# Branch-phase trip loop of the sync, scalar, vector and tensor programs: hardware `Fori` replaced by Python unrolling

A Trainium2 kernel in raw Bass, reviewed for correctness before it was run.

## The reference

~~~python
import jax, jax.numpy as jnp
from jax import lax
import numpy as np
D_MODEL = 2048
BATCH = 1
SEQ = 256
DEPTH = 1
N_META = 16
BLOCK = 128
PAD = BLOCK - N_META
EPS = 1e-6
NEG = -1e30
FOX_HEADS = 8
FOX_HEAD_DIM = D_MODEL // 16
FOX_WIDTH = FOX_HEADS * FOX_HEAD_DIM
CONV_CH = D_MODEL // 2
CONV_K = 3
GLA_HEADS = 4
GLA_DK = D_MODEL // 16
GLA_DV = D_MODEL // 8
GLA_RANK = 16
GLA_TAU = 16.0
D_FF = D_MODEL * 11 // 4
MLP_CONV_K = 3
SPLIT_SIZES = (FOX_WIDTH, FOX_WIDTH, FOX_WIDTH, FOX_HEADS,
               CONV_CH, CONV_CH, CONV_CH,
               GLA_HEADS * GLA_DK, GLA_HEADS * GLA_DK, GLA_HEADS * GLA_DV, GLA_HEADS * GLA_DV, GLA_RANK,
               D_MODEL, D_MODEL, D_MODEL)
N_IN = sum(SPLIT_SIZES)
SPLIT_POINTS = tuple(sum(SPLIT_SIZES[:i + 1]) for i in range(len(SPLIT_SIZES) - 1))
FOX_F_START = 3 * FOX_WIDTH
kernel_name = 'hybrid_fox_shortconv_gla_block'
def _rmsnorm(x, g):
    xf = x.astype(jnp.float32)
    y = xf * lax.rsqrt(jnp.mean(xf * xf, axis=-1, keepdims=True) + EPS)
    return (y * g.astype(jnp.float32)).astype(x.dtype)
def _causal_dwconv(x, w):
    k_width, ch = w.shape
    return lax.conv_general_dilated(x, w[:, None, :].astype(x.dtype), window_strides=(1,),
                                    padding=[(k_width - 1, 0)],
                                    dimension_numbers=('NWC', 'WIO', 'NWC'),
                                    feature_group_count=ch)
def _to_heads_padded(t, n_heads):
    b, l, w = t.shape
    t = t.reshape(b, l, n_heads, w // n_heads).transpose(0, 2, 1, 3)
    return jnp.pad(t, ((0, 0), (0, 0), (PAD, 0), (0, 0)))
def _from_heads_padded(t):
    b, h, lp, dh = t.shape
    return t[:, :, PAD:].transpose(0, 2, 1, 3).reshape(b, lp - PAD, h * dh)
def _fox_attention(q, k, v, logf):
    bn, nh, lp, dh = q.shape
    nb = lp // BLOCK
    c = jnp.cumsum(logf, axis=-1)
    pos = jnp.arange(lp)
    key_valid = pos >= PAD
    qb = jnp.moveaxis(q.reshape(bn, nh, nb, BLOCK, dh), 2, 0)
    cb = jnp.moveaxis(c.reshape(bn, nh, nb, BLOCK), 2, 0)
    scale = dh ** -0.5
    def one_block(args):
        qi, ci, i = args
        s = jnp.einsum('bhqd,bhkd->bhqk', qi, k, preferred_element_type=jnp.float32) * scale
        s = s + ci[..., None] - c[:, :, None, :]
        qpos = i * BLOCK + jnp.arange(BLOCK)
        mask = (pos[None, :] <= qpos[:, None]) & key_valid[None, :]
        p = jax.nn.softmax(jnp.where(mask, s, NEG), axis=-1)
        return jnp.einsum('bhqk,bhkd->bhqd', p.astype(v.dtype), v)
    out = lax.map(one_block, (qb, cb, jnp.arange(nb)))
    return jnp.moveaxis(out, 0, 2).reshape(bn, nh, lp, dh)
def _gla_chunked(q, k, v, logg):
    bn, nh, lp, dk = q.shape
    dv = v.shape[-1]
    nc = lp // BLOCK
    f32 = jnp.float32
    def to_chunks(t):
        return jnp.moveaxis(t.astype(f32).reshape(bn, nh, nc, BLOCK, t.shape[-1]), 2, 0)
    causal = jnp.tril(jnp.ones((BLOCK, BLOCK), dtype=bool))
    def step(state, inp):
        qc, kc, vc, gc = inp
        b = jnp.cumsum(gc, axis=2)
        diff = b[:, :, :, None, :] - b[:, :, None, :, :]
        decay = jnp.exp(jnp.where(causal[None, None, :, :, None], diff, -jnp.inf))
        att = jnp.einsum('bhtd,bhsd,bhtsd->bhts', qc, kc, decay)
        o = (jnp.einsum('bhts,bhsv->bhtv', att, vc)
             + jnp.einsum('bhtd,bhdv->bhtv', qc * jnp.exp(b), state))
        b_last = b[:, :, -1:, :]
        state = (jnp.exp(b_last[:, :, 0, :])[..., None] * state
                 + jnp.einsum('bhsd,bhsv->bhdv', kc * jnp.exp(b_last - b), vc))
        return state, o
    s0 = jnp.zeros((bn, nh, dk, dv), f32)
    _, o = lax.scan(step, s0, (to_chunks(q), to_chunks(k), to_chunks(v), to_chunks(logg)))
    return jnp.moveaxis(o, 0, 2).reshape(bn, nh, lp, dv)
def setup_inputs(seed: int = 0) -> dict:
    key = jax.random.key(seed)
    ks = jax.random.split(key, 20)
    def nrm(k, shape, scale):
        return jax.random.normal(k, shape, jnp.float32) * scale
    w_in = nrm(ks[3], (DEPTH, D_MODEL, N_IN), D_MODEL ** -0.5)
    w_in = w_in.at[:, :, FOX_F_START:FOX_F_START + FOX_HEADS].multiply(0.1)
    return {
        'x': nrm(ks[0], (BATCH, SEQ, D_MODEL), 1.0),
        'meta_tokens': nrm(ks[1], (N_META, D_MODEL), 1.0),
        'norm1_g': 1.0 + nrm(ks[2], (DEPTH, D_MODEL), 0.1),
        'w_in': w_in,
        'fox_b_f': 3.0 + nrm(ks[4], (DEPTH, FOX_HEADS), 0.1),
        'gate_b': nrm(ks[5], (DEPTH, 3 * D_MODEL), 0.01),
        'conv_w': nrm(ks[6], (DEPTH, CONV_K, CONV_CH), CONV_K ** -0.5),
        'gla_w_g2': nrm(ks[7], (DEPTH, GLA_RANK, GLA_HEADS * GLA_DK), GLA_RANK ** -0.5),
        'gla_b_g': nrm(ks[8], (DEPTH, GLA_HEADS * GLA_DK), 0.1),
        'gla_norm_g': 1.0 + nrm(ks[9], (DEPTH, GLA_HEADS * GLA_DV), 0.1),
        'w_a_o': nrm(ks[10], (DEPTH, FOX_WIDTH, D_MODEL), FOX_WIDTH ** -0.5),
        'w_b_o': nrm(ks[11], (DEPTH, CONV_CH, D_MODEL), CONV_CH ** -0.5),
        'w_c_o': nrm(ks[12], (DEPTH, GLA_HEADS * GLA_DV, D_MODEL), (GLA_HEADS * GLA_DV) ** -0.5),
        'w_o': nrm(ks[13], (DEPTH, D_MODEL, D_MODEL), D_MODEL ** -0.5),
        'norm2_g': 1.0 + nrm(ks[14], (DEPTH, D_MODEL), 0.1),
        'w_up': nrm(ks[15], (DEPTH, D_MODEL, 2 * D_FF), D_MODEL ** -0.5),
        'mlp_conv_w': nrm(ks[16], (DEPTH, MLP_CONV_K, 2 * D_FF), MLP_CONV_K ** -0.5),
        'w_down': nrm(ks[17], (DEPTH, D_FF, D_MODEL), D_FF ** -0.5),
        'final_norm_g': 1.0 + nrm(ks[18], (D_MODEL,), 0.1),
    }
def reference(x, meta_tokens, norm1_g, w_in, fox_b_f, gate_b, conv_w, gla_w_g2, gla_b_g,
              gla_norm_g, w_a_o, w_b_o, w_c_o, w_o, norm2_g, w_up, mlp_conv_w, w_down,
              final_norm_g):
    f32 = jnp.float32
    bn = x.shape[0]
    meta = jnp.broadcast_to(meta_tokens[None].astype(x.dtype), (bn, N_META, D_MODEL))
    h = jnp.concatenate([meta, x], axis=1)
    for l in range(DEPTH):
        xn = _rmsnorm(h, norm1_g[l])
        proj = xn @ w_in[l]
        (qa, ka, va, fa, sc_b, sc_c, sc_h, qc, kc, vc, rc, glr,
         g_a, g_b, g_c) = jnp.split(proj, SPLIT_POINTS, axis=-1)
        logf = jax.nn.log_sigmoid(fa.astype(f32) + fox_b_f[l].astype(f32))
        logf = jnp.pad(logf.transpose(0, 2, 1), ((0, 0), (0, 0), (PAD, 0)))
        oa = _fox_attention(_to_heads_padded(qa, FOX_HEADS), _to_heads_padded(ka, FOX_HEADS),
                            _to_heads_padded(va, FOX_HEADS), logf)
        ya = _from_heads_padded(oa) @ w_a_o[l]
        yb = (sc_b * _causal_dwconv(sc_c * sc_h, conv_w[l])) @ w_b_o[l]
        logg = jax.nn.log_sigmoid((glr @ gla_w_g2[l]).astype(f32) + gla_b_g[l].astype(f32)) / GLA_TAU
        oc = _gla_chunked(_to_heads_padded(qc * (GLA_DK ** -0.5), GLA_HEADS),
                          _to_heads_padded(kc, GLA_HEADS), _to_heads_padded(vc, GLA_HEADS),
                          _to_heads_padded(logg, GLA_HEADS))
        oc = _from_heads_padded(oc).astype(h.dtype)
        oc = _rmsnorm(oc.reshape(oc.shape[0], oc.shape[1], GLA_HEADS, GLA_DV),
                      gla_norm_g[l].reshape(GLA_HEADS, GLA_DV)).reshape(oc.shape)
        yc = (jax.nn.silu(rc) * oc) @ w_c_o[l]
        gbias = gate_b[l]
        mix = (jax.nn.sigmoid(g_a + gbias[:D_MODEL]) * ya
               + jax.nn.sigmoid(g_b + gbias[D_MODEL:2 * D_MODEL]) * yb
               + jax.nn.sigmoid(g_c + gbias[2 * D_MODEL:]) * yc)
        h = h + mix @ w_o[l]
        u = _causal_dwconv(_rmsnorm(h, norm2_g[l]) @ w_up[l], mlp_conv_w[l])
        u_gate, u_up = jnp.split(u, 2, axis=-1)
        h = h + (jax.nn.silu(u_gate) * u_up) @ w_down[l]
    return _rmsnorm(h, final_norm_g)[:, N_META:]
_drawn_inputs = setup_inputs
def setup_inputs(seed=0):
    import zlib
    import numpy as np
    out = dict(_drawn_inputs(seed))
    spreads = {}
    factors = {'fox_b_f': 50.656, 'gate_b': 24.155, 'gla_b_g': 4.522}
    for name, (base, spread) in spreads.items():
        noise = np.random.default_rng([zlib.crc32(name.encode()), seed]).standard_normal(out[name].shape)
        drawn = base * np.exp(spread * noise) if base else spread * noise
        out[name] = __import__('jax').numpy.asarray(drawn.astype(out[name].dtype))
    for name, factor in factors.items():
        out[name] = (out[name] * factor).astype(out[name].dtype)
    return out
~~~

## The kernel before

This version passed the check below.

Parts that the change does not touch are left out, as marked.

~~~python
from contextlib import ExitStack
import concourse.bass as bass
from concourse import mybir
ALU = mybir.AluOpType
ACT = mybir.ActivationFunctionType
F32 = mybir.dt.float32
F32R = mybir.dt.float32r
AX_X = mybir.AxisListType.X
P = 128
EPS = 1e-6
NEG = -1e30
SLOTS = 4
LOOK = 3
KJ = 4
COLS = 256
YP = 4
class Phase:
    def __init__(self, prev, trips, segments):
        self.trips, self.n = trips, sum(segments)
        self.base = prev.base + prev.trips * prev.n if prev else SLOTS
        self.land0 = [prev.land0[s] + prev.trips * prev.uses[s] for s in range(SLOTS)] if prev else [0] * SLOTS
        last = min(segments[-1], prev.segments[-1]) if prev else SLOTS
# ... lines 23 to 39 left out
def hybrid_layer(nc, x, meta_tokens, norm1_g, w_in, fox_b_f, gate_b, conv_w, gla_w_g2, gla_b_g,
                 gla_norm_g, w_a_o, w_b_o, w_c_o, w_o, norm2_g, w_up, mlp_conv_w, w_down,
                 final_norm_g, out):
    _, SEQ, D = x.shape
    META = meta_tokens.shape[0]
    T = META + SEQ
    KT = D // P
    FH = fox_b_f.shape[1]
    CONV_K, CH = conv_w.shape[1:]
    FW = w_a_o.shape[1]
    RANK, GK = gla_w_g2.shape[1:]
    GH = GK // P
    GV = w_c_o.shape[1]
    DFF = w_down.shape[1]
    FT = DFF // P
    BKT = FW // P
    Q0 = META - (CONV_K - 1)
    NQ = T - Q0
    QM = META - Q0
    C0 = Q0 - (CONV_K - 1)
    NC = T - C0
    SB = 8
    LEVELS = (64, 32, 16, 8)
    LV = len(LEVELS)
    NA, NB = 3 * P + META, 4 * P
    NSB = T // SB
    DV = GV // GH
    assert META == 2 * SB and SEQ == 2 * P and FW == CH == GV == 8 * P and DV == 2 * P and CONV_K == 3
    FOX_Q = 0
    FOX_K = FOX_Q + FW
    FOX_V = FOX_K + FW
    FOX_F = FOX_V + FW
    SC_B = FOX_F + FH
    SC_C = SC_B + CH
    SC_H = SC_C + CH
    GLA_Q = SC_H + CH
    GLA_K = GLA_Q + GK
    GLA_V = GLA_K + GK
    GLA_R = GLA_V + GV
    GLA_LR = GLA_R + GV
    GATES = GLA_LR + RANK
    SM_LR, SM_N = 32, 48
    BR = Phase(None, GH, [4] * 9)
    GT = Phase(BR, D // COLS, [4, 4, 4, 3, 3])
    WO = Phase(GT, D // COLS // 2, [4, 4])
    UP = Phase(WO, DFF // COLS, [4, 4])
    DN = Phase(UP, D // COLS // 2, [4, 4, 3, 4, 4, 3])
    BR_SET, BR_PER = (1, 1), (4, 4)
    GT_SET = tuple(BR_SET[s] + BR.trips * BR_PER[s] for s in range(2))
    WO_SET = tuple(GT_SET[s] + GT.trips * 3 for s in range(2))
    UP_SET = tuple(WO_SET[s] + WO.trips for s in range(2))
    DN_SET = tuple(UP_SET[s] + UP.trips for s in range(2))
    with ExitStack() as ctx:
        def sem(name):
            return ctx.enter_context(nc.semaphore(name))
        keep = ExitStack()
        def sb(name, shape, dt=F32, scope=None):
            return (scope or keep).enter_context(nc.sbuf_tensor(name, shape, dt))
        ps = ctx.enter_context(nc.psum_tensor("ps", [P, 8, 512], F32))
        AUX = [ps[:, 4 + b, :] for b in range(4)]
# ... lines 100 to 109 left out
        NPAR = BG + GH
# ... lines 111 to 179 left out
        NTRI = NSB * (SB * (SB + 1) // 2)
# ... lines 181 to 257 left out
        gate_conv, gate_silu, act_full, act_hi, act_lo = (sem(n) for n in ("gate_conv", "gate_silu", "act_full", "act_hi_ok", "act_lo_ok"))
        h3_scaled, h3_squared, yt_ps, yt_copied = (sem(n) for n in ("h3_scaled", "h3_squared", "yt_ps", "yt_copied"))
        sums_done, fst_ps, fst_inv, fst_root, y_scaled, y_out = (sem(n) for n in ("sums_done", "fst_ps", "fst_inv", "fst_root", "y_scaled", "y_out"))
        def panel(buf, s):
            return buf[:, s, :].rearrange("p (j n) -> p j n", j=KJ)
        def tiles(buf, s, j, n):
            return buf[:, s, j * COLS + n * P:j * COLS + (n + 1) * P]
        tri_at = [NSB * sum(SB - u for u in range(r)) for r in range(SB)]
        def tri_r(r):
            return tri[:, tri_at[r]:tri_at[r] + NSB * (SB - r)].rearrange("p (i t) -> p i t", i=NSB)
        def subs(row):
            return row.rearrange("p (i t) -> p i t", t=SB)
        def chunks(row):
            return row[:, META:T].rearrange("p (c t) -> p c t", c=2)
        wi = w_in[0]
        block = ctx.enter_context(nc.Block())
        @block.sync
        def _(sp):
            sp.dma_start(prow[0:KT, 0, :], norm1_g[0].rearrange("(a b) -> a b", b=P)).then_inc(g1_in, 16)
            sp.dma_start(xa[:], meta_tokens).then_inc(g1_in, 16)
            for c in range(4):
                cols = slice(c * KJ * P, (c + 1) * KJ * P)
                sp.dma_start(xb[:, :, cols], x[0, :, cols].rearrange("(b p) n -> p b n", p=P)).then_inc(x_in[c], 16)
            sp.wait_ge(narrow_zero, 1)
            nwk = nw[:, 0:KT * SM_N].rearrange("p (k n) -> p k n", n=SM_N)
            sp.dma_start(nwk[:, :, 0:FH], wi[:, FOX_F:FOX_F + FH].rearrange("(k p) n -> p k n", p=P)).then_inc(narrow_in, 16)
            sp.dma_start(nwk[:, :, SM_LR:SM_LR + RANK],
                         wi[:, GLA_LR:GLA_LR + RANK].rearrange("(k p) n -> p k n", p=P)).then_inc(narrow_in, 16)
            sp.dma_start(wg2[:], gla_w_g2[0]).then_inc(small_in, 16)
            sp.dma_start(bf[:], fox_b_f[0].rearrange("(a b) -> a b", b=1)).then_inc(small_in, 16)
            for at, src, rows in ((N2, norm2_g[0], KT), (NF, final_norm_g, KT),
                                  (GB, gate_b[0], 3 * KT), (GN, gla_norm_g[0], 8), (BG, gla_b_g[0], GH)):
                sp.dma_start(prow[at:at + rows, 0, :], src.rearrange("(a b) -> a b", b=P)).then_inc(par_in, 16)
            sp.dma_start(prow[0:CONV_K * CH // P, 1, :], conv_w[0].rearrange("k (a b) -> (k a) b", b=P)).then_inc(par_in, 16)
            for k in range(CONV_K):
                sp.dma_start(prow[0:2 * FT, 2 + k, :], mlp_conv_w[0, k].rearrange("(a b) -> a b", b=P)).then_inc(par_in, 16)
            def load(ph, i, q, w, k0, col):
                sp.wait_ge(lo_ready, ph.before(i, q))
                if k0 == 0:
                    sp.sem_inc(sp_turn, 1)
                s = ph.slot(q)
                parts = 2 if q < SLOTS else 1
                kts = KJ // parts
                for j in range(0, KJ, kts):
                    sp.dma_start(panel(raw, s)[:, j:j + kts, :],
                                 w[(k0 + j) * P:(k0 + j + kts) * P, bass.ds(col, COLS)].rearrange("(j p) n -> p j n", p=P)
                                 ).then_inc(landed[s], 16)
            with sp.Fori(0, BR.trips) as i:
                for q in range(4):
                    sp.wait_ge(lo_ready, BR.before(i, q))
                    s = BR.slot(q)
                    for n, col in enumerate((GLA_Q, GLA_K)):
                        sp.dma_start(panel(raw, s)[:, :, n * P:(n + 1) * P],
                                     wi[q * KJ * P:(q + 1) * KJ * P, bass.ds(i * P + col, P)]
                                     .rearrange("(j p) n -> p j n", p=P)).then_inc(landed[s], 16)
                for p_, col in enumerate((GLA_V, FOX_V, FOX_K, FOX_Q, GLA_R, SC_C, SC_H, SC_B)):
                    for q in range(4):
                        load(BR, i, 4 * (p_ + 1) + q, wi, q * KJ, i * COLS + col)
            with sp.Fori(0, GT.trips) as i:
                for g in range(3):
                    for q in range(4):
                        load(GT, i, 4 * g + q, wi, q * KJ, i * COLS + (GATES + g * D))
                for g, w in enumerate((w_a_o, w_b_o, w_c_o)):
                    for q in range(2):
                        load(GT, i, 12 + 2 * g + q, w[0], q * KJ, i * COLS)
            with sp.Fori(0, WO.trips) as i:
                for q in range(8):
                    load(WO, i, q, w_o[0], (q % 4) * KJ, i * (2 * COLS) + (q // 4) * COLS)
            with sp.Fori(0, UP.trips) as i:
                for q in range(8):
                    load(UP, i, q, w_up[0], (q % 4) * KJ, i * COLS + (q // 4) * DFF)
            with sp.Fori(0, DN.trips) as i:
                for q in range(22):
                    load(DN, i, q, w_down[0], (q % 11) * KJ, i * (2 * COLS) + (q // 11) * COLS)
            for h in range(YP):
                for b in range(2):
                    sp.wait_ge(y_scaled, 2 * h + b + 1)
                    sp.dma_start(out[0, b * P:(b + 1) * P, h * (D // YP):(h + 1) * (D // YP)],
                                 ybuf[:, b, h * (D // YP):(h + 1) * (D // YP)]).then_inc(y_out, 16)
            sp.wait_ge(y_out, 2 * YP * 16)
        @block.gpsimd
        def _(pool):
            nc.gpsimd.memset(ident[:], 0.0).then_inc(const_set, 1)
            pool.wait_ge(const_set, 1)
            nc.gpsimd.affine_select(out=ident[:], in_=ident[:], compare_op=ALU.not_equal, fill=1.0, base=0,
                                    pattern=[[-1, P]], channel_multiplier=1).then_inc(const_set, 1)
            nc.gpsimd.memset(nw[:], 0.0).then_inc(narrow_zero, 1)
            nc.gpsimd.memset(ones[:], 1.0).then_inc(const_set, 1)
            for pair in range(1, KT // 2 - 2):
                pool.wait_ge(xt_squared, pair + 1)
                if pair > 1:
                    pool.wait_ge(xsq_sum, pair - 1)
                nc.gpsimd.tensor_tensor(sq1[:, 0], sq1[:, 0], sq1[:, 1 + pair % 2], ALU.add).then_inc(xsq_sum, 1)
            pool.wait_ge(rs1_ready, 1)
            pool.wait_ge(set_free[1], 1)
# ... lines 353 to 379 left out
        def _(act):
# ... lines 381 to 388 left out
            act.wait_ge(g1_ps, 1)
            nc.scalar.copy(g1[:], ps[:, 2, 0:KT]).then_inc(g1_ok, 1)
            act.wait_ge(g1_ok, 1)
            def square_input(pair):
                act.wait_ge(xt_copied, pair + 1)
                if pair in (3, 4, 5):
                    act.wait_ge(xsq_sum, pair - 2)
                buf = 0 if pair == 0 else 1 + pair % 2 if pair < 6 else pair - 3
                nc.scalar.activation(sq1[:, buf], hT[:, 2 * pair:2 * pair + 2, :], ACT.Square).then_inc(xt_squared, 1)
            def round_input(pair):
                for kt in (2 * pair, 2 * pair + 1):
                    ins = nc.scalar.activation(xh[:, kt, :], hT[:, kt, :], ACT.Copy, scale=g1[:, kt:kt + 1])
                ins.then_inc(xg_hi, 1)
            for pair in range(KT // 2 - 1):
                square_input(pair)
                if pair == KT // 2 - 2:
                    square_input(pair + 1)
                round_input(pair)
                if pair == 3:
                    act.wait_ge(narrow_in, 32)
                    nc.scalar.copy(nw_h[:], nw[:]).then_inc(narrow_hi, 1)
            round_input(KT // 2 - 1)
            for q in range(LOOK):
                round_panel(BR, 0, q)
            act.wait_ge(par_t, 1)
            nc.scalar.copy(par[:, N2:], ps[:, 2, N2:NPAR])
            nc.scalar.copy(cvw[:].rearrange("p k a -> p (k a)"), ps[:, 2, P:P + CONV_K * CH // P])
            nc.scalar.copy(mcw[:].rearrange("p k a -> p (k a)"), ps[:, 3, 0:CONV_K * 2 * FT]).then_inc(set_free[1], 1)
            act.wait_ge(stat_inv, 1)
            nc.scalar.activation(rstd[:], rinv[:], ACT.Sqrt).then_inc(stat_root, 1)
            act.wait_ge(f_scaled, 1)
            act.wait_ge(small_in, 32)
            nc.scalar.activation(flog, fsc, ACT.Abs, bias=bf[:, 0:1]).then_inc(f_abs, 1)
            act.wait_ge(f_abs, 1)
            nc.scalar.activation(flog, flog, ACT.Exp, scale=-1.0).then_inc(z_exp, 1)
            for n, (g0, g1_) in enumerate(((0, 1), (1, GH))):
                act.wait_ge(z_min, g1_)
                for g in range(g0, g1_):
                    ins = nc.scalar.activation(lall[:, g, :], AUX[g][:, 0:T], ACT.Abs, bias=par[:, BG + g:BG + g + 1])
                ins.then_inc(z_abs, 1)
                act.wait_ge(z_abs, n + 1)
                nc.scalar.activation(lall[:, g0:g1_, :], lall[:, g0:g1_, :], ACT.Exp, scale=-1.0).then_inc(z_exp, 1)
            act.wait_ge(z_exp, 2)
            nc.scalar.activation(lall[:, 0:1, :], lall[:, 0:1, :], ACT.Ln, bias=ones[:, 0:1]).then_inc(z_log, 1)
            nc.scalar.activation(flog, flog, ACT.Ln, bias=ones[0:FH, 0:1]).then_inc(f_log, 1)
            act.wait_ge(z_exp, 3)
            nc.scalar.activation(lall[:, 1:GH, :], lall[:, 1:GH, :], ACT.Ln, bias=ones[:, 0:1]).then_inc(z_log, 1)
            with act.Fori(0, BR.trips) as i:
                for q in range(BR.n):
                    round_panel(BR, i, q + LOOK)
                    if q == 0:
                        act.wait_ge(b_ready, i + 1)
                        nc.scalar.activation(bh[:], ball[:, bass.ds(i, 1), :].rearrange("p a t -> p (a t)"),
                                             ACT.Copy, scale=1.0 / 16).then_inc(bh_ready, 1)
                        act.wait_ge(bh_ready, i + 1)
                        nc.scalar.activation(eb[:], bh[:], ACT.Exp).then_inc(eb_ready, 1)
                    if q == 3:
                        act.wait_ge(tri_sub, i + 1)
                        nc.scalar.activation(tri[:], tri[:], ACT.Exp).then_inc(tri_exp, 1)
                    if q == 4:
                        act.wait_ge(off_sub, i + 1)
                        nc.scalar.activation(ql[:, :, META:T], ql[:, :, META:T], ACT.Abs)
                        nc.scalar.activation(ql[:, LV - 1, 0:META], ql[:, LV - 1, 0:META], ACT.Abs).then_inc(off_abs, 1)
                        nc.scalar.activation(kd[:], kd[:], ACT.Exp, scale=-1.0)
                        act.wait_ge(off_abs, i + 1)
                        nc.scalar.activation(ql[:, :, META:T], ql[:, :, META:T], ACT.Exp, scale=-1.0)
                        nc.scalar.activation(ql[:, LV - 1, 0:META], ql[:, LV - 1, 0:META], ACT.Exp, scale=-1.0).then_inc(off_exp, 1)
                    if q == 8:
                        act.wait_ge(kd_ps, i + 1)
                        nc.scalar.copy(kdtok0[:], AUX[0][0:META, 0:P])
                        nc.scalar.copy(kdtok[:], AUX[0][:, P:2 * P]).then_inc(kdtok_ready, 1)
                    if q == 11:
                        act.wait_ge(gv_ps, i + 1)
                        nc.scalar.copy(gvt[:].rearrange("p c v -> p (c v)"), AUX[2][:, 0:2 * DV])
                        nc.scalar.copy(gvt0[:], AUX[3][0:META, 0:DV]).then_inc(gvt_ready, 1)
                    if q == 13:
                        act.wait_ge(st0_ps, i + 1)
                        nc.scalar.copy(state[:, 0, :], AUX[3][:, 0:DV]).then_inc(st0_ready, 1)
                    if q == 15:
                        act.wait_ge(go_ps, i + 1)
                        nc.scalar.activation(osq[:], ps[:, 5:8:2, Q0:T], ACT.Square)
                        for e in range(2):
                            ins = nc.scalar.activation(on[:, e, :], AUX[1 + 2 * e][:, Q0:T], ACT.Copy,
                                                       scale=par[:, bass.ds(i * 2 + (GN + e), 1)])
                        ins.then_inc(go_copied, 1)
                    if q == 17:
                        act.wait_ge(vt_ps, i + 1)
                        nc.scalar.copy(vtok[:].rearrange("p c h d -> p (c h d)"), AUX[2])
                        nc.scalar.copy(vtok0[:].rearrange("p h d -> p (h d)"), AUX[1][0:META, 0:2 * P]).then_inc(vtok_ready, 1)
                    if q == 19:
                        act.wait_ge(gstat_inv, i + 1)
                        nc.scalar.activation(rstd[:, 0:NQ], rinv[:, 0:NQ], ACT.Sqrt).then_inc(gstat_root, 1)
                    if q == 21:
                        act.wait_ge(ctok_ps, i + 1)
                        nc.scalar.copy(ctok[:].rearrange("p b h -> p (b h)"), AUX[2][:, 0:2 * FH])
# ... lines 484 to 504 left out
                    if q == 30:
                        act.wait_ge(pv_ps, i * 2 + 2)
                        nc.scalar.copy(bo_h[:, 0, bass.ds(i * 2, 2), :], ps[:, 5:8:2, Q0:T]).then_inc(oa_hi, 1)
                    if q == BR.n - 1:
                        act.wait_ge(ob_full, i + 1)
                        nc.scalar.copy(bo_h[:, 1, bass.ds(i * 2, 2), :], cy).then_inc(ob_hi, 1)
            nc.scalar.activation(warm[:], ones[:, 0:1], ACT.Sigmoid)
            with act.Fori(0, GT.trips) as i:
                for q in range(GT.n):
                    round_panel(GT, i, q + LOOK)
# ... lines 515 to 521 left out
                    if q == GT.n - 1:
                        act.wait_ge(mix_full, i + 1)
                        nc.scalar.copy(mix_h[:, bass.ds(i * 2, 2), :], mixf[:]).then_inc(mix_hi, 1)
            with act.Fori(0, WO.trips) as i:
                for q in range(WO.n):
                    round_panel(WO, i, q + LOOK)
# ... lines 528 to 548 left out
            up_trip(0, True)
            with act.Fori(1, UP.trips) as i:
                up_trip(i, False)
            def down_trip(i, last):
                for q in range(DN.n):
# ... lines 554 to 557 left out
                    if q % 11 == 10:
# ... lines 559 to 564 left out
                        ins.then_inc(h3_scaled, 1)
            with act.Fori(0, DN.trips - 1) as i:
                down_trip(i, False)
            down_trip(DN.trips - 1, True)
# ... lines 569 to 571 left out
        def _(dve):
# ... lines 573 to 627 left out
            split_input(7)
            split_panel(BR, 0, 0)
            dve.wait_ge(stat_ps, 1)
            link(nc.vector.tensor_scalar(var[:], ps[:, 1, 0:T], 1.0 / D, EPS, ALU.mult, ALU.add))
            linked(0)
            nc.vector.reciprocal(rinv[:], var[:]).then_inc(stat_inv, 1)
            dve.wait_ge(stat_root, 1)
            link(nc.vector.tensor_tensor(newt[:], rstd[:], rstd[:], ALU.mult))
            linked(0)
            link(nc.vector.scalar_tensor_tensor(out=newt[:], in0=newt[:], scalar=-0.5, in1=var[:], op0=ALU.mult, op1=ALU.mult))
            linked(0)
            nc.vector.scalar_tensor_tensor(out=rs1[:], in0=newt[:], scalar=1.5, in1=rstd[:],
                                           op0=ALU.add, op1=ALU.mult).then_inc(rs1_ready, 1)
            dve.wait_ge(rs1_ready, 1)
            dve.wait_ge(narrow_ps, 1)
            nc.vector.tensor_tensor(fsc, ps[0:FH, 0, 0:T], rs1[0:FH, :], ALU.mult).then_inc(f_scaled, 1)
            nc.vector.tensor_tensor(glr, ps[SM_LR:SM_LR + RANK, 0, 0:T], rs1[SM_LR:SM_LR + RANK, :],
                                    ALU.mult).then_inc(set_free[0], 1)
            dve.wait_ge(small_in, 32)
            dve.wait_ge(f_scaled, 1)
            link(nc.vector.tensor_scalar(fmin, fsc, bf[:, 0:1], 0.0, ALU.add, ALU.min))
            dve.wait_ge(set_free[1], 1)
            for g in range(GH):
                dve.wait_ge(z_ps, g + 1)
                nc.vector.tensor_scalar(zall[:, g, :], AUX[g][:, 0:T], par[:, BG + g:BG + g + 1], 0.0, ALU.add, ALU.min).then_inc(z_min, 1)
            split_panel(BR, 0, 1)
            nc.vector.memset(psum_row[:], 1.0)
            nc.vector.memset(gqk[:, 0, 0:Q0], 0.0)
            link(nc.vector.memset(every[:], 0.0))
            linked(0)
            link(nc.vector.memset(subs(every[:])[:, :, 0:1], 1.0))
            split_panel(BR, 0, 2)
            def sum_gates(g):
                for a, b in ((0, META), (META, META + P), (META + P, T)):
                    ins = nc.vector.tensor_tensor_scan(ball[:, g, a:b], zall[:, g, a:b], lall[:, g, a:b], 0.0, ALU.add, ALU.subtract)
                ins.then_inc(b_ready, 1)
            dve.wait_ge(z_min, GH)
            dve.wait_ge(z_log, 1)
            sum_gates(0)
            dve.wait_ge(f_log, 1)
            nc.vector.tensor_tensor_scan(crow[:], fmin, flog, 0.0, ALU.add, ALU.subtract).then_inc(c_ready, 1)
            dve.wait_ge(z_log, 2)
            for g in range(1, GH):
                sum_gates(g)
            dve.wait_ge(c_ready, 1)
            dve.wait_ge(mask_step, 21)
            dve.wait_ge(b_ready, GH)
            straight_done()
            with dve.Fori(0, BR.trips) as i:
                trip(27)
                for q in range(BR.n):
                    split_panel(BR, i, q + LOOK)
                    bs, q16, k16 = subs(bh[:]), subs(gqk[:, 0, :]), subs(gqk[:, 1, :])
                    if q == 0:
                        dve.wait_ge(bh_ready, i + 1)
                    if q == 14:
                        dve.wait_ge(st1_ready, i + 1)
                        link(nc.vector.memset(cst[:].bitcast(F32), 0.0))
                        for h in range(2):
                            ins = nc.vector.tensor_scalar(cneg[:, h, :], crow[:], ident[0:FH, bass.ds(i * 2 + h, 1)], -1.0,
                                                          ALU.mult, ALU.mult)
                        link(ins)
                        linked(i)
                        link(nc.vector.tensor_copy(cst[0:FH], cneg[:]))
                        linked(i)
                        nc.vector.tensor_tensor(cst[32:32 + FH], cneg[:], cst[0:FH].bitcast(F32), ALU.subtract).then_inc(cneg_ready, 1)
                    if q < 3:
                        for r in ((0, 1), (2, 3, 4), (5, 6, 7))[q]:
                            ins = nc.vector.tensor_tensor(tri_r(r), bs[:, :, r:SB], bs[:, :, r:r + 1].broadcast_to([P, NSB, SB - r]),
                                                          ALU.subtract)
                        if q == 2:
                            ins.then_inc(tri_sub, 1)
                    if q == 3:
                        for n, level in enumerate(LEVELS):
                            a = 0 if level == META // 2 else META
                            own = bh[:, a:T].rearrange("p (i t) -> p i t", t=2 * level)
                            nc.vector.tensor_tensor(ql[:, n, a:T].rearrange("p (i t) -> p i t", t=2 * level), own,
                                                    own[:, :, level - 1:level].broadcast_to([P, (T - a) // (2 * level), 2 * level]),
                                                    ALU.subtract)
                        nc.vector.tensor_scalar(kd[:, 0:META], bh[:, 0:META], bh[:, META - 1:META], None, ALU.subtract)
                        nc.vector.tensor_scalar(kd[:, META:META + P], bh[:, META:META + P], bh[:, META + P - 1:META + P], None,
                                                ALU.subtract).then_inc(off_sub, 1)
                    if q == 5:
                        dve.wait_ge(set_free[0], i * BR_PER[0] + (BR_SET[0] + 1))
                        dve.wait_ge(off_exp, i + 1)
                        nc.vector.tensor_tensor(kd[:], kd[:], gqk[:, 1, 0:META + P], ALU.mult).then_inc(kd_ready, 1)
                        last8 = ql[:, LV - 1, 0:META]
                        for n, dst in ((1, kl), (0, ql)):
                            ins = nc.vector.tensor_tensor(dst[:, LV - 1, 0:META], last8, gqk[:, n, 0:META], ALU.mult)
                            if n:
                                link(ins)
                            ins = nc.vector.tensor_tensor(dst[:, :, META:T], ql[:, :, META:T],
                                                          gqk[:, n, META:T].unsqueeze(1).broadcast_to([P, LV, 2 * P]), ALU.mult)
                            if n:
                                link(ins)
                                linked(i)
# ... lines 724 to 775 left out
                    if q in (21, 22):
                        h = q - 21
                        S = AUX[1 + 2 * h]
# ... lines 779 to 840 left out
                    if q == 3:
                        pair_done(BR, i, q)
                        nc.vector.tensor_tensor(gqk[:, 1, :], ps[:, 1, 0:T], rs1[:], ALU.mult)
                        nc.vector.scalar_tensor_tensor(out=gqk[:, 0, Q0:T], in0=ps[:, 0, Q0:T], scalar=float(P) ** -0.5, in1=rs1[:, Q0:T],
                                                       op0=ALU.mult, op1=ALU.mult).then_inc(set_free[0], 1)
                    if q == 19:
                        pair_done(BR, i, q)
                        nc.vector.scalar_tensor_tensor(out=fq[:, :, Q0:T], in0=pset(0, NQ), scalar=float(P) ** -0.5,
                                                       in1=rs1[:, Q0:T].unsqueeze(1).broadcast_to([P, 2, NQ]),
                                                       op0=ALU.mult, op1=ALU.mult).then_inc(set_free[0], 1)
                    if q in (7, 11, 15, 23, 27, 31):
                        dst, a, n = {7: (gv[:], 0, T), 11: (fv[:], 0, T), 15: (fk[:], 0, T), 23: (gr, Q0, NQ),
                                     27: (cc, C0, NC), 31: (ch, C0, NC)}[q]
                        evacuate(dst, BR, i, q, (q // 4) % 2, n, a)
                    if q == BR.n - 1:
                        pair_done(BR, i, q)
                        nc.vector.tensor_tensor(cy, cy, pset(2, NQ), ALU.mult).then_inc(ob_full, 1)
                        dve.wait_ge(ob_hi, i + 1)
                        nc.vector.tensor_tensor(bo_l[:, 1, bass.ds(i * 2, 2), :], cy,
                                                bo_h[:, 1, bass.ds(i * 2, 2), :].bitcast(F32), ALU.subtract).then_inc(bo_lo, 1)
                trips_done(BR.trips)
            with dve.Fori(0, GT.trips) as i:
                trip(1)
                for q in range(GT.n):
# ... lines 865 to 892 left out
            straight_done()
            with dve.Fori(0, WO.trips) as i:
                for q in range(WO.n):
                    split_panel(WO, i, q + LOOK)
# ... lines 897 to 957 left out
            up_trip(0, True)
            with dve.Fori(1, UP.trips) as i:
                up_trip(i, False)
            trips_done(UP.trips)
# ... lines 962 to 992 left out
            down_trip(0, True, False)
            with dve.Fori(1, DN.trips - 1) as i:
                down_trip(i, False, False)
            trips_done(DN.trips - 1)
# ... lines 997 to 1020 left out
        def _(pe):
# ... lines 1022 to 1133 left out
                    for c in range(2):
                        tok = slice(META + c * P, META + (c + 1) * P)
                        nc.tensor.matmul(o[:, tok], gvt[:, c, cols], att[:, tok], start=True, stop=False)
                        ins = nc.tensor.matmul(o[:, tok], state[:, c, cols], qe[:, tok], start=False, stop=True)
                ins.then_inc(go_ps, 1)
            def fox_scores(i):
                pe.wait_ge(set_free[0], i * BR_PER[0] + (BR_SET[0] + 3))
                pe.wait_ge(set_free[1], i * BR_PER[1] + (BR_SET[1] + 2))
                pe.wait_ge(cneg_ready, i + 1)
                pe.wait_ge(vtok_ready, i + 1)
                for h in range(2):
                    S = AUX[1 + 2 * h]
                    for at, q_at, keys in ((0, META + P, T), (T, META, META + P)):
                        nc.tensor.matmul(S[:, at:at + keys], fq[:, h, q_at:q_at + P], fk[:, h, 0:keys], start=True, stop=False)
                        nc.tensor.matmul(S[:, at:at + keys], ones_r[:], cst[:, h, 0:keys], start=False, stop=True)
                    at = T + META + P
                    nc.tensor.matmul(S[:, at:at + META], ones_r[:], cst[:, h, 0:META], start=True, stop=False)
                    nc.tensor.matmul(S[:, at:at + META], fq[:, h, Q0:Q0 + P], fk[:, h, 0:META], start=False,
                                     stop=True).then_inc(score_ps, 1)
                for c in range(2):
                    nc.tensor.transpose(AUX[2][:, c * FH:(c + 1) * FH], crow[:, META + c * P:META + (c + 1) * P],
                                        ident[0:FH, 0:FH])
                nc.tensor.transpose(AUX[2][0:QM, 2 * FH:3 * FH], crow[:, Q0:META], ident[0:FH, 0:FH]).then_inc(ctok_ps, 1)
            def fox_transposes(i, h):
                pe.wait_ge(p_ready, i * 2 + (h + 1))
                if h == 0:
                    pe.wait_ge(ctok_copied, i + 1)
                else:
                    pe.wait_ge(pt_copied, i * 2 + 1)
                t1 = T
                nc.tensor.transpose(AUX[0][:, 0:P], sc[:, h, META + P:T], ident[:])
                nc.tensor.transpose(AUX[0][:, P:2 * P], sc[:, h, META:META + P], ident[:])
                nc.tensor.transpose(AUX[0][:, 2 * P:3 * P], sc[:, h, t1 + META:t1 + META + P], ident[:])
                nc.tensor.transpose(AUX[2][0:META, 0:P], sc[:, h, 0:META], ident[:])
                nc.tensor.transpose(AUX[2][0:META, P:2 * P], sc[:, h, t1:t1 + META], ident[:])
                nc.tensor.transpose(AUX[2][0:META, 2 * P:2 * P + QM], sc[0:QM, h, t1 + META + P:t1 + 2 * META + P],
                                    ident[0:QM, 0:QM]).then_inc(pt_ps, 1)
            def fox_output(i, h):
                pe.wait_ge(pt_copied, i * 2 + (h + 1))
                o = AUX[1 + 2 * h]
                nc.tensor.matmul(o[:, META + P:T], vtok[:, 1, h, :], pt[:, 0:P], start=True, stop=False)
                nc.tensor.matmul(o[:, META + P:T], vtok[:, 0, h, :], pt[:, P:2 * P], start=False, stop=False)
                nc.tensor.matmul(o[:, META + P:T], vtok0[:, h, :], pt0[:, 0:P], start=False, stop=True)
                nc.tensor.matmul(o[:, META:META + P], vtok[:, 0, h, :], pt[:, 2 * P:3 * P], start=True, stop=False)
                nc.tensor.matmul(o[:, META:META + P], vtok0[:, h, :], pt0[:, P:2 * P], start=False, stop=True)
                nc.tensor.matmul(o[:, Q0:META], vtok0[:, h, :], pt0[:, 2 * P:2 * P + QM], start=True, stop=True).then_inc(pv_ps, 1)
            window = [(0, T)] * 4 + [(Q0, NQ), (Q0, NQ), (C0, NC), (C0, NC), (Q0, NQ)]
            with pe.Fori(0, BR.trips) as i:
                for q in range(BR.n):
                    pair = q // 4
                    st = pair % 2 if pair < 8 else 2
                    if q % 4 == 0 and pair < 8:
                        pe.wait_ge(set_free[st], i * BR_PER[st] + (BR_SET[st] + pair // 2))
                    if q == 32:
                        pe.wait_ge(oa_lo, i + 1)
                    a, n = window[pair]
                    use_panel(BR, i, q, st, x_window((q % 4) * KJ, a, n), n, q % 4 == 0, q % 4 == 3, 0 if pair else Q0)
                    gla_state_parts(i, q)
                    if q == 14:
                        gla_output(i)
                    if q == 17:
                        pe.wait_ge(gsq_sum, i + 1)
                        nc.tensor.matmul(AUX[0][:, 0:NQ], ones[:], osq[:, 0, :], start=True, stop=True).then_inc(gstat_ps, 1)
                    if q == 16:
                        pe.wait_ge(go_copied, i + 1)
                        pe.wait_ge(set_free[0], i * BR_PER[0] + (BR_SET[0] + 2))
                        for h in range(2):
                            for c in range(2):
                                nc.tensor.transpose(AUX[2][:, (2 * c + h) * P:(2 * c + h + 1) * P],
                                                    fv[:, h, META + c * P:META + (c + 1) * P], ident[:])
                            ins = nc.tensor.transpose(AUX[1][0:META, h * P:(h + 1) * P], fv[:, h, 0:META], ident[:])
                        ins.then_inc(vt_ps, 1)
                    if q == 20:
                        fox_scores(i)
                    if q == 25:
                        fox_transposes(i, 0)
                    if q == 27:
                        fox_transposes(i, 1)
                        fox_output(i, 0)
                    if q == 29:
                        fox_output(i, 1)
            with pe.Fori(0, GT.trips) as i:
                for q in range(GT.n):
                    if q < 12:
                        g, kq = q // 4, q % 4
                        st, before = g % 2, g // 2
                        mv = x_window(kq * KJ, Q0, NQ)
                        last = 3
                    else:
                        g, kq = (q - 12) // 2, q % 2
                        st, before = (g + 1) % 2, 1 + (g + 1) // 2
                        mv = (lambda g, k0: lambda j: (bo_h[:, g, k0 + j, :], bo_l[:, g, k0 + j, :]))(g, kq * KJ)
                        last = 1
                    if kq == 0:
                        pe.wait_ge(set_free[st], i * 3 + (GT_SET[st] + before))
                    if q == 12:
                        pe.wait_ge(bo_lo, BR.trips)
                    use_panel(GT, i, q, st, mv, NQ, kq == 0, kq == last)
            with pe.Fori(0, WO.trips) as i:
                for q in range(WO.n):
                    st, kq = q // 4, q % 4
# ... lines 1235 to 1250 left out
            up_trip(0, True)
            with pe.Fori(1, UP.trips) as i:
                up_trip(i, False)
            def transpose_rows(pair, count):
# ... lines 1255 to 1279 left out
            down_trip(0, True)
            with pe.Fori(1, DN.trips - 1) as i:
                down_trip(i, False)
            down_trip(DN.trips - 1, False, True)
# ... lines 1284 to 1289 left out
_INS = ['x', 'meta_tokens', 'norm1_g', 'w_in', 'fox_b_f', 'gate_b', 'conv_w', 'gla_w_g2', 'gla_b_g', 'gla_norm_g',
        'w_a_o', 'w_b_o', 'w_c_o', 'w_o', 'norm2_g', 'w_up', 'mlp_conv_w', 'w_down', 'final_norm_g']
def kernel(**inputs):
    import numpy as _np
    import concourse.bacc as _bacc
    from concourse import mybir as _mybir
    from concourse.bass_utils import run_bass_kernel_spmd as _run
    nc = _bacc.Bacc("TRN2", target_bir_lowering=False, num_devices=1)
    arrays, args = {}, []
    for name in _INS:
        a = _np.ascontiguousarray(inputs[name])
        arrays[f"in_{name}_dram"] = a
        args.append(nc.dram_tensor(f"in_{name}_dram", a.shape, _mybir.dt.from_np(a.dtype), kind="ExternalInput").ap())
    args.append(nc.dram_tensor("out_dram", inputs['x'].shape, F32, kind="ExternalOutput").ap())
# ... lines 1304 to 1307 left out
~~~

## The change

The first phase (`BR`) runs `GH` = 4 trips of 36 weight panels on each engine. This version writes those four trips out at build time in the sync, scalar, vector and tensor programs instead of looping on the engine. Slice offsets and semaphore targets become constants, and the register arithmetic and back-edge branch of each trip disappear. The later phases keep their loops.

~~~diff
--- before.py
+++ after.py
@@ -301,9 +301,9 @@
                 for j in range(0, KJ, kts):
                     sp.dma_start(panel(raw, s)[:, j:j + kts, :],
                                  w[(k0 + j) * P:(k0 + j + kts) * P, bass.ds(col, COLS)].rearrange("(j p) n -> p j n", p=P)
                                  ).then_inc(landed[s], 16)
-            with sp.Fori(0, BR.trips) as i:
+            for i in range(BR.trips):
                 for q in range(4):
                     sp.wait_ge(lo_ready, BR.before(i, q))
                     s = BR.slot(q)
                     for n, col in enumerate((GLA_Q, GLA_K)):
@@ -432,9 +432,9 @@
             nc.scalar.activation(lall[:, 0:1, :], lall[:, 0:1, :], ACT.Ln, bias=ones[:, 0:1]).then_inc(z_log, 1)
             nc.scalar.activation(flog, flog, ACT.Ln, bias=ones[0:FH, 0:1]).then_inc(f_log, 1)
             act.wait_ge(z_exp, 3)
             nc.scalar.activation(lall[:, 1:GH, :], lall[:, 1:GH, :], ACT.Ln, bias=ones[:, 0:1]).then_inc(z_log, 1)
-            with act.Fori(0, BR.trips) as i:
+            for i in range(BR.trips):
                 for q in range(BR.n):
                     round_panel(BR, i, q + LOOK)
                     if q == 0:
                         act.wait_ge(b_ready, i + 1)
@@ -672,9 +672,9 @@
             dve.wait_ge(c_ready, 1)
             dve.wait_ge(mask_step, 21)
             dve.wait_ge(b_ready, GH)
             straight_done()
-            with dve.Fori(0, BR.trips) as i:
+            for i in range(BR.trips):
                 trip(27)
                 for q in range(BR.n):
                     split_panel(BR, i, q + LOOK)
                     bs, q16, k16 = subs(bh[:]), subs(gqk[:, 0, :]), subs(gqk[:, 1, :])
@@ -1177,9 +1177,9 @@
                 nc.tensor.matmul(o[:, META:META + P], vtok[:, 0, h, :], pt[:, 2 * P:3 * P], start=True, stop=False)
                 nc.tensor.matmul(o[:, META:META + P], vtok0[:, h, :], pt0[:, P:2 * P], start=False, stop=True)
                 nc.tensor.matmul(o[:, Q0:META], vtok0[:, h, :], pt0[:, 2 * P:2 * P + QM], start=True, stop=True).then_inc(pv_ps, 1)
             window = [(0, T)] * 4 + [(Q0, NQ), (Q0, NQ), (C0, NC), (C0, NC), (Q0, NQ)]
-            with pe.Fori(0, BR.trips) as i:
+            for i in range(BR.trips):
                 for q in range(BR.n):
                     pair = q // 4
                     st = pair % 2 if pair < 8 else 2
                     if q % 4 == 0 and pair < 8:
~~~

## The check

The check is the build for the chip, then a run in the instruction-level simulator with its race detector on. The run must end, and the outputs must be finite and agree with the reference within bounds. The ways it can end:

A. it passes
B. a data race: two accesses to the same memory (SBUF, PSUM or DRAM) that nothing orders, a PSUM bank conflict among them
C. a semaphore race: a wait that different increments can meet, or an increment or clear that is not ordered with a wait and can change what the wait sees
D. deadlock or hang: instructions wait on each other for ever, whether the build finds the cycle, the simulator stops, or the run times out
E. NaN or inf turns up in an output or on the way
F. wrong values: finite, but they differ from the reference by more than the check allows
G. a read of memory that was never written or still holds another tile's data, or an access out of bounds
H. the build refuses the kernel: no space, an operand or instruction that the hardware rules do not allow, or a check of the builder such as low-precision accumulation
I. the chip stops the program with an error

## The review, before the run

**What changes for the machine.** Each engine should issue the same instructions in the same order, without the branch and the register arithmetic. The body uses `i` only in slice offsets, wait targets and helper arguments. Ordering across engines comes from counting semaphores that are never cleared in the code shown. A mix of looped and unrolled engines is therefore harmless: any loop left on the gpsimd side sees the same counts.

**DVE link bookkeeping: least trusted, because its body is not shown.** `link` counts own-engine increments, `linked(i)` waits on them, and `trip(27)` declares 27 per trip. The Python body is now traced four times before a single `trips_done(BR.trips)`.
- If `trip` did not zero the running count, the second trace would wait for roughly base + 27 + (27 + k) instead of base + 27 + k. The vector engine would then stop for ever.
- The unchanged code argues against this. `up_trip(0, True)` and then `up_trip(i, False)` trace one body twice before `trips_done(UP.trips)`, and `down_trip` does the same before `trips_done(DN.trips - 1)`. That pattern works only if each trace starts its count afresh, presumably in `trip`.
- `trips_done(BR.trips)` now sits after the Python loop, so it runs once and adds 4 × 27.

**PSUM set semaphores.**
- The tensor engine waits for `i * BR_PER[st] + (BR_SET[st] + pair // 2)`.
- Set 0 is released at q = 3, 11, 19 and 27, and set 1 at q = 7, 15, 23 and 31, taking `evacuate` as one increment. That is four each per trip, after one increment each in the straight code.
- At i = 3, pair 7, the target is 12 + 1 + 3 = 16. The count after q = 23 of that trip is 1 + 12 + 3 = 16.
- GT starts from 1 + 4·4 = 17, as before.

**Weight slots.**
- In each trip a slot receives two DMAs for the GLA q/k panel and eight single ones. That is 160 on `landed[s]` per trip and 640 over the phase.
- Reuse is held by `sp.wait_ge(lo_ready, BR.before(i, q))`, now with an integer. `round_panel(BR, 0, q)` and `split_panel(BR, 0, 0)` already pass integers to the Phase helpers.
- The look-ahead `q + LOOK` reaches 38. At i = 3 it names the same GT panels as the last loop trip did.

**Buffers reused across trips.** `cst`, `bh`, `tri`, `ql`, `kd`, `sc`, `pt` and the AUX banks have the same writers, readers and `i + 1` or `i * 2 + …` waits. The visible same-engine dependences use links or explicit waits, such as `off_abs` and `bh_ready`. An ordering supplied only by the back edge would be lost, but none of the visible code relies on one. The skill's page on advanced engine details gives branches a time cost and no fence.

**Indices.**
- `bass.ds` now receives integers. `bo_h[..., bass.ds(i * 2, 2), :]` ends at 8 of 8, and `ball` ends at 4 of 4.
- `ident[0:FH, bass.ds(i * 2 + h, 1)]` reaches column 7, and the weight columns end at their region boundaries.
- fp32 offsets stay aligned to whole elements.

**Python scoping.** No visible inner loop rebinds `i`. The moving-operand lambdas bind their arguments or are used at once.

**Size.** The straight code grows fourfold in this phase. All wait constants are small, and SBUF, PSUM and the semaphore count do not change.

**Initialisation and numerics.** `gqk[:, 0, 0:Q0]`, `every` and `psum_row` are set before the loop, as before. The arithmetic and the hi/lo splits are the same instructions, so values should not move.

The remaining doubt is the hidden helpers: a count that is not reset (hang or assertion), or an integer offset that some slice refuses.

A 0.88, B 0.03, C 0.01, D 0.04, E 0.00, F 0.01, G 0.01, H 0.02, I 0.00

Forecast: A.

## The result

The version deadlocked.

~~~text
DeadlockException: Deadlock detected!
simulate(): machine quiescent with 52 timeline(s) still parked — deadlock:
  core 0 I-11549: parked on SemWait { wait: SyncWait { sync_type: semaphore, id: 96, ant_name: Some("barrier_Pool_Activation_PE_DVE_SP_gather"), wait_mode: sem_ge_imm, wait_value: Some(4), wait_reg: None }, receive_overhead_ns: 8 }
  core 0 I-1336: parked on SemWait { wait: SyncWait { sync_type: semaphore, id: 101, ant_name: Some("landed1"), wait_mode: sem_ge_imm, wait_value: Some(240), wait_reg: None }, receive_overhead_ns: 4 }
  core 0 I-190: parked on SemWait { wait: SyncWait { sync_type: semaphore, id: 105, ant_name: Some("lo_ready"), wait_mode: sem_ge_imm, wait_value: Some(50), wait_reg: None }, receive_overhead_ns: 0 }
  core 0 I-2864: parked on SemWait { wait: SyncWait { sync_type: semaphore, id: 109, ant_name: Some("vec"), wait_mode: sem_ge_imm, wait_value: Some(143), wait_reg: None }, receive_overhead_ns: 7 }
  core 0 I-2865: parked on DeviceAcquire { device: Engine { engine: DVE, component: WAIT_STAGE }, role: OTHER, parts: DeviceParts { mask: 65535, mode: 0 } }
  core 0 I-2867: parked on DeviceAcquire { device: Engine { engine: DVE, component: WAIT_STAGE }, role: OTHER, parts: DeviceParts { mask: 65535, mode: 0 } }
  core 0 I-2869: parked on DeviceAcquire { device: Engine { engine: DVE, component: WAIT_STAGE }, role: OTHER, parts: DeviceParts { mask: 65535, mode: 0 } }
  core 0 I-2871: parked on DeviceAcquire { device: Engine { engine: DVE, component: WAIT_STAGE }, role: OTHER, parts: DeviceParts { mask: 65535, mode: 0 } }
  core 0 I-2872: parked on DeviceAcquire { device: Engine { engine: DVE, component: WAIT_STAGE }, role: OTHER, parts: DeviceParts { mask: 65535, mode: 0 } }
  core 0 I-2874: parked on DeviceAcquire { device: Engine { engine: DVE, component: WAIT_STAGE }, role: OTHER, parts: DeviceParts { mask: 65535, mode: 0 } }
  core 0 I-2875: parked on DeviceAcquire { device: Engine { engine: DVE, component: WAIT_STAGE }, role: OTHER, parts: DeviceParts { mask: 65535, mode: 0 } }
  core 0 I-2876: parked on DeviceAcquire { device: Engine { engine: DVE, component: WAIT_STAGE }, role: OTHER, parts: DeviceParts { mask: 65535, mode: 0 } }
  core 0 I-2882: parked on DeviceAcquire { device: Engine { engine: DVE, component: ISSUE_QUEUE }, role: OTHER, parts: DeviceParts { mask: 65535, mode: 0 } }
  core 0 I-5763: parked on DeviceAcquire { device: Engine { engine: PE, component: WAIT_STAGE }, role: OTHER, parts: DeviceParts { mask: 65535, mode: 0 } }
  core 0 I-5763:
~~~

## The repair

A later version passed the same check. Against the failing version:

~~~diff
--- before.py
+++ after.py
@@ -852,19 +852,19 @@
                         dst, a, n = {7: (gv[:], 0, T), 11: (fv[:], 0, T), 15: (fk[:], 0, T), 23: (gr, Q0, NQ),
                                      27: (cc, C0, NC), 31: (ch, C0, NC)}[q]
                         evacuate(dst, BR, i, q, (q // 4) % 2, n, a)
                     if q == BR.n - 1:
                         pair_done(BR, i, q)
                         nc.vector.tensor_tensor(cy, cy, pset(2, NQ), ALU.mult).then_inc(ob_full, 1)
                         dve.wait_ge(ob_hi, i + 1)
                         nc.vector.tensor_tensor(bo_l[:, 1, bass.ds(i * 2, 2), :], cy,
                                                 bo_h[:, 1, bass.ds(i * 2, 2), :].bitcast(F32), ALU.subtract).then_inc(bo_lo, 1)
-                trips_done(BR.trips)
+            trips_done(BR.trips)
             with dve.Fori(0, GT.trips) as i:
                 trip(1)
                 for q in range(GT.n):
                     split_panel(GT, i, q + LOOK)
                     if q in (3, 7, 11):
                         g = q // 4
                         evacuate(gate[:, g], GT, i, q, g % 2, NQ, Q0)
                     if q == 13:
                         dve.wait_ge(gate_ready, i * 3 + 1)
~~~

## Why

**The lines.** In the vector program `trips_done(BR.trips)` stands at the same indentation as `for q in range(BR.n):`. It is therefore the last statement of the trip body. Under `with dve.Fori(0, BR.trips) as i:` Python ran that body once while building, so the call ran once. The change to `for i in range(BR.trips):` left the line where it was, so the call now runs four times, the first time at the end of trip 0.

**The arithmetic.** The bodies of `link`, `linked`, `straight_done`, `trip` and `trips_done` are left out. The figures below take them as follows: `link` adds one to `vec`, `linked(i)` waits for base + 27·i + links so far in the trip, and `trips_done(n)` moves the base on by n·27.

- The visible straight code has six links: `var`, `newt` twice, `fmin`, `every`, and the `memset` of `subs(every[:])`. The base is 6 if the left-out lines add no link, which the reported wait value bears out.
- Trip 0 runs with base 6 and makes its 27 links, so `vec` stands at 33. Then `trips_done(BR.trips)` adds 4·27 = 108, and the base becomes 114.
- In trip 1 the first visible `linked(i)` is in the `q == 5` block, after two links (the two products for `kl`). It should wait for 6 + 27 + 2 = 35. It waits for 114 + 27 + 2 = 143.

The report names exactly this value: I-2864 is parked on `vec` with `wait_value: Some(143)`.

**Who waits for whom.** The waiter is that `linked(i)` wait of the vector program. The count can reach only 35 there. Every further `link` comes later in the same in-order program, so nothing ahead of the wait can raise `vec`, and nothing behind it can run. The instructions parked on the DVE `WAIT_STAGE` and `ISSUE_QUEUE` are the queue behind it.

The other engines then run dry. At `q == 5` the vector engine has passed `split_panel(BR, i, q + LOOK)` for panel 8 of trip 1 and goes no further. I-190 is parked on `lo_ready` at 50; the report names no engine for it, but the low instruction number fits the sync program, whose loads wait on that semaphore. The wait for `landed1` at 240 is 160 from trip 0 plus 32 + 3·16 from trip 1. That is panel 13 of trip 1, if slots go by `q` modulo 4. `lo_ready` is presumably raised by `split_panel`, whose body is not printed.

**The repair.** Its only change moves `trips_done(BR.trips)` out one level, after the fourth trip. The base stays at 6 for all four trips, and the waits become 6 + 27·i + k, which the links reach. It then moves on once, to 114, before the `GT` loop. This cures the fault: the wait targets are right again and no check is weakened. The repaired version passes with all four unrolled loops in place, so the unrolling of sync, scalar and tensor code was not at fault. Tracing `trip(27)` four times was harmless too.

**Not settled.** The exact helper bodies are not shown, nor which engine holds I-1336 and the barrier wait I-11549. The exact fit of 143 and the one-line repair leave little room for another cause.

## On a chip

A chip would hang as well: the vector engine would wait for a count that only its own later instructions could raise. The Trainium skill's page on debugging hangs lists unsatisfiable semaphore waits among the causes of kernel hangs, and an execute that outlives its limit ends in a timeout. No chip run is shown.

## The review in hindsight

The review put its least trust in the right place, the DVE link bookkeeping, and named the right kind of failure there. It then closed the question with a false statement: "`trips_done(BR.trips)` now sits after the Python loop, so it runs once and adds 4 × 27." The indentation was assumed, not read. In the printed listing the line is aligned with `for q in range(BR.n):`, one level inside the trip loop, while `trips_done(UP.trips)` is aligned with its `with`.

The suspicion about `trip` not resetting its count was reasonable and turned out unfounded. The same question had to be put to every build-time call in the body. Reading `trips_done(BR.trips)` as part of the body gives a base that jumps by 108 after trip 0, and a wait in trip 1 for 143 against a count of 35. The excess of 108 follows from visible lines and the review's own reading of the helper; the exact figures also assume that the left-out lines add no link before that wait beyond the 27 of trip 0. Letter D received only 0.04.

## What to carry to other kernels

When a hardware loop traced once is turned into a Python loop, list every statement in its body that changes build-time state, not only those that emit instructions. Such a statement now runs once per trip, and a total for the whole loop gets added several times. Read the indentation of the closing bookkeeping line in the full listing, because the diff may not contain it. Then work out the first wait of the second trip in numbers against the increments in front of it.
